# A change to a kernel

A Trainium2 kernel in raw Bass. Each change is traced through the code before it is run; then its result is given, and at the end why.

## The inputs

From the reference program:

~~~python
D_MODEL = 2048
BATCH = 1
SEQ = 256
DEPTH = 1
HEAD_DIM = 128
ATTN_WIDTH = D_MODEL // 2
N_ATTN_HEADS = ATTN_WIDTH // HEAD_DIM
CONV_WIDTH = D_MODEL - ATTN_WIDTH
CONV_GROUPS = CONV_WIDTH // HEAD_DIM
CONV_KERNEL = 31
ROT_DIM = HEAD_DIM // 4
ROPE_THETA = 500000.0
MOBA_BLOCK = 256
MOBA_TOPK = 3
Q_CHUNK = 32
D_FF = 4 * D_MODEL
FFN_CONV_KERNEL = 3
IN_COLS = 3 * ATTN_WIDTH + 2 * CONV_WIDTH
EPS = 1e-5
kernel_name = "hymba_moba_conformer_convffn"
_drawn_inputs = setup_inputs
def setup_inputs(seed: int = 0) -> dict:
    key = jax.random.key(seed)
    ks = jax.random.split(key, 16)
    f32 = jnp.float32
    nrm = lambda k, shape, s: jax.random.normal(k, shape, f32) * s
    return {
        "x": nrm(ks[0], (BATCH, SEQ, D_MODEL), 1.0),
        "norm_mix_g": 1.0 + nrm(ks[1], (DEPTH, D_MODEL), 0.02),
        "w_in": nrm(ks[2], (DEPTH, D_MODEL, IN_COLS), D_MODEL ** -0.5),
        "attn_out_g": 1.0 + nrm(ks[3], (DEPTH, ATTN_WIDTH), 0.02),
        "conv_dw_w": nrm(ks[4], (DEPTH, CONV_KERNEL, CONV_WIDTH), CONV_KERNEL ** -0.5),
        "conv_dw_b": nrm(ks[5], (DEPTH, CONV_WIDTH), 0.02),
        "conv_ln_g": 1.0 + nrm(ks[6], (DEPTH, CONV_WIDTH), 0.02),
        "conv_ln_b": nrm(ks[7], (DEPTH, CONV_WIDTH), 0.02),
        "w_out": nrm(ks[8], (DEPTH, D_MODEL, D_MODEL), D_MODEL ** -0.5),
        "norm_ffn_g": 1.0 + nrm(ks[9], (DEPTH, D_MODEL), 0.02),
        "w_up": nrm(ks[10], (DEPTH, D_MODEL, 2 * D_FF), D_MODEL ** -0.5),
        "ffn_dw_w": nrm(ks[11], (DEPTH, FFN_CONV_KERNEL, 2 * D_FF), FFN_CONV_KERNEL ** -0.5),
        "ffn_dw_b": nrm(ks[12], (DEPTH, 2 * D_FF), 0.02),
        "w_down": nrm(ks[13], (DEPTH, D_FF, D_MODEL), D_FF ** -0.5),
        "norm_final_g": 1.0 + nrm(ks[14], (D_MODEL,), 0.02),
    }
def setup_inputs(seed=0):
    import zlib
    import numpy as np
    out = dict(_drawn_inputs(seed))
    spreads = {}
    factors = {'attn_out_g': 5.025,
     'conv_dw_b': 3.365,
     'conv_ln_g': 6.344,
     'conv_ln_b': 7.953,
     'norm_ffn_g': 4.559,
     'ffn_dw_b': 4.75,
     'norm_final_g': 2.778}
    for name, (base, spread) in spreads.items():
        noise = np.random.default_rng([zlib.crc32(name.encode()), seed]).standard_normal(out[name].shape)
        drawn = base * np.exp(spread * noise) if base else spread * noise
        out[name] = __import__('jax').numpy.asarray(drawn.astype(out[name].dtype))
    for name, factor in factors.items():
        out[name] = (out[name] * factor).astype(out[name].dtype)
    return out
~~~

## The kernel

This version passes the check below. Parts that the changes do not touch are left out, as marked.

~~~python
import concourse.bass as bass
from concourse import mybir
P = 128
D_MODEL = 2048
SEQ = 256
HEAD = 128
HEADS = 8
ROT = 32
D_FF = 8192
CONV_K = 31
EPS = 1e-5
NEG = -3.0e38
KC = D_MODEL // P
TT = SEQ // P
# ... lines 15 to 18 left out
AHEAD = 3
CONV_TILES = 8
C_EARLY = 7
S_V = C_EARLY
S_QK = S_V + 4
S_CLAST = S_QK + HEADS
# ... lines 25 to 28 left out
G_SLABS = GC + 4
G_UNITS = 2 * G_SLABS
# ... lines 31 to 33 left out
TILES_IN = 2 * CONV_TILES + 2 * HEADS
T_FFN = TILES_IN + OUT_TILES
C_MIX, C_FFN, C_ATT, C_CB, C_LG, C_LB, C_CW = 0, 16, 32, 40, 48, 56, 64
C_FW = C_CW + CONV_TILES * CONV_K
C_END = C_FW + 4 * 2 * (D_FF // P)
def first_tile(slab):
    return 2 * slab if slab < S_V else 2 * (slab - 4)
def build(nc, x_t, params, rope, final_g, slabs, out):
# ... lines 42 to 51 left out
    MX = HX + KC * 512 * 4
    XT = MX + KC * 512 * 4
    X2 = XT + KC * SEQ * 4
    VV = X2 + TT * D_MODEL * 4
    QK = VV + TT * 1024 * 4
    PAR = QK + 2 * 512 * 4
    CS = PAR + (C_END * 4 + 31) // 32 * 32
    IDT = CS + 2 * SEQ * 4
    ONE = IDT + P * 4
    ROTM = ONE + P * 4
    COP = ROTM + ROT * 4
    SML = COP + 4 * SEQ * 4
    SIG = SML + 256
# ... lines 65 to 68 left out
    mixed = at("mixed", MX, [P, KC, 512], f32r)
    xn = at("xn", MX, [P, KC, SEQ])
    MXB = MX + HEADS * 512 * 4
    odd_taps = at("odd_taps", MXB, [P, SEQ])
    nrm = at("nrm", MXB + 1024, [P, 4, SEQ])
    conv = at("conv", MXB + 8192, [P, CONV_TILES, SEQ])
    x_res = at("x_res", XT, [P, KC, SEQ])
# ... lines 76 to 81 left out
    attn = at("attn", o + 4608, [P, SEQ])
    mask = at("mask", o + 5632, [P, 384])
    x2 = at("x2", X2, [P, TT, D_MODEL])
    v_tok = at("v_tok", VV, [P, TT, 1024])
    swish = at("swish", VV, [P, CONV_TILES, SEQ])
    sq = at("sq", VV, [P, 4, SEQ])
    sq_sum = at("sq_sum", VV + 4096, [P, 4, SEQ])
    junk = at("junk", VV, [P, 512])
    qk = at("qk", QK, [P, 2, 2, SEQ])
    par = at("par", PAR, [P, C_END])
    cs = at("cs", CS, [ROT, 2, SEQ])
    ident = at("ident", IDT, [P, P])
    ones = at("ones", ONE, [P, P])
    rotm = at("rotm", ROTM, [ROT, ROT])
    right_half = at("right_half", COP, [P, 4, SEQ])
    small = at("small", SML, [P, 64])
    sig = at("sig", SIG, [P, SEQ])
# ... lines 99 to 106 left out
    mhalf = small[:, 16:18]
    eps = small[:, 18:19]
    ssq = small[:, 20:28]
    rs1, rs2 = small[:, 28:30], small[:, 30:32]
# ... lines 111 to 117 stand in the diff
             "swish_ready chi_ready clo_ready res_ready x2t_done x2_copied "
             "cv_ready gate_ready act_ready act_hi act_lo down_freed "
             "fin_in fin_sq fin_pow fin_ready pad_ready x2_final").split()
    S = {n: nc.alloc_semaphore(n) for n in names}
    slab_loaded = [nc.alloc_semaphore(f"slab_loaded{i}") for i in range(RAWS)]
    x_loaded = [nc.alloc_semaphore(f"x_loaded{i}") for i in range(4)]
    out_stored = [nc.alloc_semaphore(f"out_stored{i}") for i in range(4)]
    def col(c, n=1):
        return par[:, c:c + n]
# ... lines 127 to 129 left out
        return w_lo[:, (u // 2) % RAWS, (u % 2) * UNIT:(u % 2 + 1) * UNIT]
    def raw_unit(u):
        return raw[:, (u // 2) % RAWS, (u % 2) * UNIT:(u % 2 + 1) * UNIT]
# ... lines 133 to 140 stand in the diff
                    sp.wait_ge(S["unit_done"], i * (2 * RAWS) + (2 * s + 2 - 2 * RAWS))
                    sp.dma_start(raw[:, s, :], src).then_inc(slab_loaded[s], 16)
            sp.wait_ge(S["x2t_done"], 2)
            sp.dma_start(g_row[:, :], final_g).then_inc(S["g_loaded"], 16)
            for k in range(4):
                sp.wait_ge(S["x2_final"], k + 1)
                tk, half = k // 2, k % 2
                sp.dma_start(out[tk * P:(tk + 1) * P, half * 1024:(half + 1) * 1024],
                             x2[:, tk, half * 1024:(half + 1) * 1024]).then_inc(out_stored[k], 16)
            for k in range(4):
                sp.wait_ge(out_stored[k], 16)
        @block.gpsimd
        def _(pool):
            c = [0]
            def link(ins):
                c[0] += 1
                ins.then_inc(S["consts_ready"], 1)
                pool.wait_ge(S["consts_ready"], c[0])
            nc.gpsimd.memset(ones[:, :], 1.0).then_inc(S["consts_ready"], 1)
# ... lines 160 to 176 left out
            for h in range(HEADS):
                pool.wait_ge(S["ms_ready"], h + 1)
                nc.gpsimd.tensor_tensor(r, t2, mhalf, ALU.pow).then_inc(S["pow_done"], 1)
            pool.wait_ge(S["fin_sq"], 1)
            nc.gpsimd.tensor_tensor(rs2, rs1, mhalf, ALU.pow).then_inc(S["fin_pow"], 1)
        CONSTS = 11
# ... lines 183 to 193 stand in the diff
                a.wait_ge(slab_loaded[(u // 2) % RAWS], slab_count)
                if u >= HIS:
# ... lines 196 to 204 stand in the diff
                    a.wait_ge(S["sq_added"], n)
                nc.scalar.activation(sq[:, :, :], x_res[:, q * nq:(q + 1) * nq, :], ACT.Square)\
                    .then_inc(S["squared"], 1)
            def split_x(n):
                for q in range(4):
                    a.wait_ge(S["xn_ready"], KC * n + (q + 1) * nq)
                    nc.scalar.activation(hx[:, q * nq:(q + 1) * nq, 0:SEQ], xn[:, q * nq:(q + 1) * nq, :], ACT.Copy)\
                        .then_inc(S["xhi_ready"], 1)
            def root(n):
                a.wait_ge(S["var_ready"], n + 1)
                nc.scalar.activation(nrm[:, 1, :], nrm[:, 0, :], ACT.Sqrt).then_inc(S["root_ready"], 1)
            for q in range(4):
                a.wait_ge(x_loaded[q], 16)
                squares(q, q)
            for u in range(AHEAD):
                if u == 0:
                    split_hi(0)
            root(0)
# ... lines 223 to 240 stand in the diff
                a.wait_ge(S["max_ready"], h + 1)
                nc.scalar.activation(probs[:, 0:P], scores[:, 0:P], ACT.Exp, bias=negmax[:, 0:1],
                                     accum_out=L[:, 0:1])
                nc.scalar.activation(probs[:, P:384], scores[:, P:384], ACT.Exp, bias=negmax[:, 1:2],
                                     accum_out=L[:, 1:2]).then_inc(S["exp_done"], 1)
            def copy_pt(h):
                a.wait_ge(S["pt_done"], h + 1)
                nc.scalar.activation(probs_t[:, :], DB[1][:, 0:384], ACT.Copy).then_inc(S["pt_copied"], 1)
            def square_pv(h):
                a.wait_ge(S["pv_done"], h + 1)
                for i in range(TT):
                    last = nc.scalar.activation(probs[:, i * P:(i + 1) * P], DB[2][:, i * P:(i + 1) * P], ACT.Square,
                                                scale=float(HEAD) ** -0.5, accum_out=ms[:, i:i + 1])
# ... lines 254 to 266 stand in the diff
                    for tk in range(TT):
# ... lines 268 to 313 stand in the diff
                        nc.scalar.activation(swish[:, i, :], conv[:, i, :], ACT.Silu, scale=col(C_LG + i),
                                             bias=col(C_LB + i)).then_inc(S["swish_ready"], 1)
# ... lines 316 to 329 stand in the diff
                    if not (last and ahead >= G_UNITS):
                        split_hi(U_FFN + ahead,
                                 g * (16 * G_SLABS // RAWS) + 16 * (S_FFN // RAWS + ahead // 2 // RAWS + 1),
                                 g * G_UNITS + (U_FFN + ahead - HIS + 1))
                    if k < 2 * GC:
                        copy_half(k, g * G_UNITS + (U_FFN + k + 1))
# ... lines 336 to 345 left out
            for n in range(4):
                for tk in range(TT):
                    a.wait_ge(S["down_freed"], 2 * (4 * (GROUPS - 1) + n) + tk + 1)
                    if 2 * n + tk:
                        a.wait_ge(S["fin_in"], 2 * n + tk)
                    nc.scalar.activation(junk[:, :], x2[:, tk, n * 512:(n + 1) * 512], ACT.Square,
                                         scale=float(D_MODEL) ** -0.5,
                                         accum_out=ssq[:, 4 * tk + n:4 * tk + n + 1]).then_inc(S["fin_in"], 1)
        @block.vector
        def _(v):
            chain = [0]
            def link(ins):
                chain[0] += 1
                ins.then_inc(S["dve_chain"], 1)
                v.wait_ge(S["dve_chain"], chain[0])
            def split_lo(u, ready=None):
                v.wait_ge(S["hi_ready"], u + 1 if ready is None else ready)
                nc.vector.tensor_tensor(lo_unit(u), raw_unit(u), hi_unit(u).bitcast(f32), ALU.subtract)\
                    .then_inc(S["lo_ready"], 1)
            def add_halves(out_ap, t, copied=None):
                v.wait_ge(S["half_copied"], t + 1 if copied is None else copied)
                return nc.vector.tensor_tensor(out_ap, U[t % 4][:, 0:SEQ], right_half[:, t % 4, :], ALU.add)
            def add_squares(n, q):
                v.wait_ge(S["squared"], n + 1)
                nc.vector.tensor_reduce(sq_sum[:, q, :], sq[:, :, :].rearrange("p c t -> p t c"), axis=AX.X,
                                        op=ALU.add).then_inc(S["sq_added"], 1)
            def inverse_root(n, total, width):
                link(nc.vector.tensor_scalar(nrm[:, 0, :], total, 1.0 / width, EPS, ALU.mult, ALU.add))
                v.sem_inc(S["var_ready"], 1)
                v.wait_ge(S["root_ready"], n + 1)
                link(nc.vector.reciprocal(nrm[:, 2, :], nrm[:, 1, :]))
                link(nc.vector.scalar_tensor_tensor(nrm[:, 1, :], nrm[:, 2, :], -0.5, nrm[:, 2, :],
                                                    ALU.mult, ALU.mult))
                link(nc.vector.tensor_tensor(nrm[:, 1, :], nrm[:, 1, :], nrm[:, 0, :], ALU.mult))
                link(nc.vector.scalar_tensor_tensor(nrm[:, 3, :], nrm[:, 1, :], 1.5, nrm[:, 2, :],
                                                    ALU.add, ALU.mult))
            def norm_x(n, gain):
                for c in range(KC):
                    nc.vector.scalar_tensor_tensor(xn[:, c, :], x_res[:, c, :], col(gain + c), nrm[:, 3, :],
                                                   ALU.mult, ALU.mult).then_inc(S["xn_ready"], 1)
# ... lines 386 to 395 left out
            v.wait_ge(S["consts_loaded"], 32)
            v.wait_ge(S["consts_ready"], CONSTS)
            v.wait_ge(S["sq_summed"], 1)
            inverse_root(0, DB[0][:, 0:SEQ], D_MODEL)
            norm_x(0, C_MIX)
            nc.vector.memset(glu[:, :, 0:CONV_K - 1], 0.0).then_inc(S["pad_ready"], 1)
            for u in range(AHEAD):
# ... lines 403 to 410 stand in the diff
                    if j == CONV_K:
                        v.wait_ge(S["conv_op"], k)
                        ins = nc.vector.tensor_tensor(conv[:, i, :], conv[:, i, :], odd_taps[:, :], ALU.add)
                    else:
                        acc = odd_taps[:, :] if j % 2 else conv[:, i, :]
                        win, w = glu[:, i, j:j + SEQ], col(C_CW + CONV_K * i + j)
                        if j == 0:
                            v.wait_ge(S["glu_ready"], i + 1)
                            v.wait_ge(S["pad_ready"], 1)
                            ins = nc.vector.tensor_scalar(acc, win, w, col(C_CB + i), ALU.mult, ALU.add)
                        elif j == 1:
                            ins = nc.vector.tensor_scalar(acc, win, w, None, ALU.mult)
# ... lines 423 to 429 stand in the diff
                ins = add_halves(conv[:, j, :], t)
                ins.then_inc(S["tile_freed"], 1)
                v.wait_ge(S["tile_freed"], t + 1)
                v.sem_inc(S["glu_in"], 1)
            def glu_gate(j):
# ... lines 435 to 452 stand in the diff
                nc.vector.tensor_tensor(rope_tmp[:, :, :], DB[3][0:ROT, :].rearrange("p (a t) -> p a t", a=2),
                                        cs[:, 1:2, :].to_broadcast([ROT, 2, SEQ]), ALU.mult)
                link(nc.vector.tensor_tensor(rows, rows, cs[:, 0:1, :].to_broadcast([ROT, 2, SEQ]), ALU.mult))
                nc.vector.tensor_tensor(rows, rows, rope_tmp[:, :, :], ALU.add).then_inc(S["roped"], 1)
            def row_max(h):
                v.wait_ge(S["scores_done"], h + 1)
                link(nc.vector.scalar_tensor_tensor(scores[:, :], DB[0][:, 0:384], SCALE, mask[:, :],
                                                    ALU.mult, ALU.add))
                nc.vector.tensor_reduce(t1[:, 0:1], scores[:, 0:P], axis=AX.X, op=ALU.max)
                link(nc.vector.tensor_reduce(t1[:, 1:2], scores[:, P:384], axis=AX.X, op=ALU.max))
# ... lines 463 to 554 stand in the diff
            nc.vector.memset(up[:, :, 0:2], 0.0).then_inc(S["pad_ready"], 1)
            v.wait_ge(S["pad_ready"], 2)
            G_LINKS = GC * 6
            chain_ffn = chain[0]
            def group(g, last):
                at_ = [0]
                def glink(ins):
# ... lines 562 to 571 stand in the diff
                        add_halves(u4[:, 2:2 + SEQ], k, g * (2 * GC) + (T_FFN + k + 1))\
                            .then_inc(S["tile_freed"], 1)
                        v.wait_ge(S["tile_freed"], g * (2 * GC) + (T_FREED + k + 1))
                        w = ffn_par(g, side, fc)
                        glink(nc.vector.tensor_scalar(c, u4[:, 2:2 + SEQ], w(2), w(3), ALU.mult, ALU.add))
                        glink(nc.vector.scalar_tensor_tensor(c, u4[:, 1:1 + SEQ], w(1), c, ALU.mult, ALU.add))
                        ins = nc.vector.scalar_tensor_tensor(c, u4[:, 0:SEQ], w(0), c, ALU.mult, ALU.add)
                        ins.then_inc(S["cv_ready"], 1)
                        if side == 1:
                            v.wait_ge(S["cv_ready"], g * (2 * GC) + (k + 1))
# ... lines 582 to 592 stand in the diff
                            blk = x2[:, tk, n * 512:(n + 1) * 512]
                            if n == 0:
                                v.wait_ge(S["x2_copied"], 8)
                            nc.vector.tensor_tensor(blk, DB[(2 * n + tk) % 4][:, :], blk, ALU.add)\
# ... lines 597 to 613 left out
            nc.vector.tensor_scalar(rs1, rs1, EPS, None, ALU.add).then_inc(S["fin_sq"], 1)
            v.wait_ge(S["fin_pow"], 1)
            v.wait_ge(S["g_loaded"], 16)
            for k in range(4):
                tk, c = k // 2, (k % 2) * 1024
# ... lines 619 to 622 left out
        def _(pe):
            def mm(dst, lhsT, rhs, start, stop):
                return nc.tensor.matmul(dst, lhsT, rhs, start=start, stop=stop)
            def tile_unit(u, b, src, ready=None, first_x=None, between=None):
                hi = hi_unit(u).rearrange("p (k e) -> p k e", e=P)
                lo = lo_unit(u).rearrange("p (k e) -> p k e", e=P)
                ready = u + 1 if ready is None else ready
                pe.wait_ge(S["hi_ready"], ready)
                for k in range(KC):
                    if first_x is not None and k % 4 == 0:
                        pe.wait_ge(S["xlo_ready"], first_x + k // 4 + 1)
                    last = mm(U[b][:, :], hi[:, k, :], src[:, k, :], k == 0, False)
# ... lines 635 to 638 left out
                for k in range(KC):
                    last = mm(U[b][:, 0:SEQ], lo[:, k, :], src[:, k, 0:SEQ], False, k == KC - 1)
                last.then_inc(S["unit_done"], 1)
            def token_unit(u, banks, src, chunks, first, final, ready=None, need=None):
                hi = hi_unit(u).rearrange("p (k e) -> p k e", e=512)
                lo = lo_unit(u).rearrange("p (k e) -> p k e", e=512)
                ready = u + 1 if ready is None else ready
                pe.wait_ge(S["hi_ready"], ready)
                for tk in range(TT):
                    for i, c in enumerate(chunks):
# ... lines 649 to 652 left out
                        last = mm(banks[tk][:, :], xl, hi[:, i, :], False, False)
                last.then_inc(S["hi_used"], 1)
                pe.wait_ge(S["lo_ready"], ready)
                for tk in range(TT):
                    for i, c in enumerate(chunks):
                        xh = src[:, c, tk * P:(tk + 1) * P]
# ... lines 659 to 672 stand in the diff
                pe.wait_ge(S["roped"], h + 1)
                q, k = qk[:, h % 2, 0, :], qk[:, h % 2, 1, :]
                mm(DB[0][:, 0:P], q[:, 0:P], k[:, 0:P], True, True)
                mm(DB[0][:, P:384], q[:, P:SEQ], k[:, :], True, True).then_inc(S["scores_done"], 1)
            def probs_transpose(h):
                pe.wait_ge(S["exp_done"], h + 1)
                for b in range(3):
                    last = nc.tensor.transpose(DB[1][:, b * P:(b + 1) * P], probs[:, b * P:(b + 1) * P],
                                               ident[:, :])
# ... lines 682 to 689 stand in the diff
                mm(DB[2][:, P:SEQ], probs_t[:, 2 * P:], v_tok[:, 1, cols], False, True).then_inc(S["pv_done"], 1)
# ... lines 691 to 699 stand in the diff
                    if t >= 4:
# ... lines 701 to 712 stand in the diff
            for j in range(C_EARLY):
                pair(j, None)
            for n in range(4):
# ... lines 716 to 723 left out
            for n in range(8):
                for i in range(2):
                    u = 2 * (S_OUT + n) + i
                    hi = hi_unit(u).rearrange("p (k d e) -> p k d e", d=4, e=P)
                    lo = lo_unit(u).rearrange("p (k d e) -> p k d e", d=4, e=P)
                    c0 = (n // 4) * 8 + 4 * i
                    if n < 4:
# ... lines 731 to 771 stand in the diff
                    if not (isinstance(g, int) and g == 0 and k < 4):
                        pe.wait_ge(S["tile_freed"], g * (2 * GC) + (TILES_IN + k - 3))
                    tile_unit(U_FFN + k, k % 4, hx, g * G_UNITS + (U_FFN + k + 1),
                              first_x=4 if isinstance(g, int) and g == 0 and k == 0 else None)
                for n in range(4):
                    if isinstance(g, int) and g == 0:
                        if n == 0:
                            pe.wait_ge(S["x2_copied"], 8)
# ... lines 780 to 794 left out
def kernel(x, norm_mix_g, w_in, attn_out_g, conv_dw_w, conv_dw_b, conv_ln_g, conv_ln_b, w_out, norm_ffn_g,
# ... lines 796 to 800 left out
    x_t = np.ascontiguousarray(x.T.reshape(KC, P, SEQ).transpose(1, 0, 2))
# ... lines 802 to 815 left out
    both = w_up.reshape(KC, P, 2, GROUPS, GC, P).transpose(3, 4, 1, 2, 0, 5)
# ... lines 817 to 820 left out
    params = np.empty((P, C_END), np.float32)
# ... lines 822 to 833 left out
    rope = np.stack([np.cos(ang), np.sin(ang)], 1).astype(np.float32)
    rope = np.ascontiguousarray(np.concatenate([rope, rope], 0))
# ... lines 836 to 842 left out
~~~

## The check

Each version is built for the chip and then run in the instruction-level simulator with its race detector on. The run must end, and the outputs must be finite and agree with the reference within bounds. A version can fail by a data race, a semaphore race, a deadlock, NaN or inf, wrong values, a read of memory that it has not written, or a refusal by the build. The simulator fills memory that was never written with NaN and refuses most reads of bytes that still belong to an earlier tile.

## Change 1, to the kernel above

~~~diff
--- before.py
+++ after.py
@@ -111,7 +111,7 @@
     bank = [nc.alloc_psum_tensor(f"bank{i}", [P, 512], f32) for i in range(8)]
     U, DB = bank[:4], bank[4:]
     names = ("x_loaded consts_loaded g_loaded out_stored consts_ready hi_ready hi_used lo_ready unit_done "
-             "half_copied tile_freed squared sq_added sq_summed var_ready root_ready rstd_ready xn_ready "
+             "half_copied half_added tile_freed squared sq_added sq_summed var_ready root_ready rstd_ready xn_ready "
              "xhi_ready xlo_ready dve_chain glu_in sig_ready glu_ready conv_op v_ready "
              "qk_ready roped rope_done scores_done max_ready exp_done pt_done pt_copied pv_done pv_sq ms_ready "
              "pow_done an_ready at_done ahi_ready alo_ready mean_done centered csq_done cvar_done y_ready "
@@ -133,8 +133,15 @@
     with nc.Block() as block:
         @block.sync
         def _(sp):
+            nq = KC // 4
+            for q in range(4):
+                sp.dma_start(x_res[:, q * nq:(q + 1) * nq, :], x_t[:, q * nq:(q + 1) * nq, :])\
+                    .then_inc(x_loaded[q], 16)
+            sp.dma_start(par[:, :], params).then_inc(S["consts_loaded"], 16)
             for s in range(RAWS):
                 sp.dma_start(raw[:, s, :], slabs[s, :, :]).then_inc(slab_loaded[s], 16)
+                if s == 0:
+                    sp.dma_start(cs[:, :, :], rope).then_inc(S["consts_loaded"], 16)
             with sp.Fori(1, SLABS // RAWS) as i:
                 for s in range(RAWS):
                     src = slabs[bass.ds(i * RAWS + s, 1), :, :].rearrange("a p n -> p (a n)")
@@ -183,11 +190,6 @@
         @block.scalar
         def _(a):
             nq = KC // 4
-            for q in range(4):
-                a.dma_start(x_res[:, q * nq:(q + 1) * nq, :], x_t[:, q * nq:(q + 1) * nq, :])\
-                    .then_inc(x_loaded[q], 16)
-            a.dma_start(par[:, :], params).then_inc(S["consts_loaded"], 16)
-            a.dma_start(cs[:, :, :], rope).then_inc(S["consts_loaded"], 16)
             def split_hi(u, slab_count=None, before=None):
                 if slab_count is None:
                     slab_count, before = 16 * ((u // 2) // RAWS + 1), u - HIS + 1
@@ -196,9 +198,9 @@
                     a.wait_ge(S["hi_used"], before)
                     a.wait_ge(S["lo_ready"], before)
                 nc.scalar.activation(hi_unit(u), raw_unit(u), ACT.Copy).then_inc(S["hi_ready"], 1)
-            def copy_half(t, done):
+            def copy_half(t, done, banks=U):
                 a.wait_ge(S["unit_done"], done)
-                nc.scalar.activation(right_half[:, t % 4, :], U[t % 4][:, SEQ:], ACT.Copy)\
+                nc.scalar.activation(right_half[:, t % 4, :], banks[t % 4][:, SEQ:], ACT.Copy)\
                     .then_inc(S["half_copied"], 1)
             def squares(q, n):
                 if n >= 1:
@@ -223,18 +225,7 @@
             split_x(0)
             for u in range(1, AHEAD):
                 split_hi(u)
-            def glu_slab(s, j, h=None):
-                u, t = 2 * s, first_tile(s)
-                split_hi(u + AHEAD)
-                copy_half(t, u + 1)
-                if h is not None:
-                    softmax_exp(h)
-                split_hi(u + 1 + AHEAD)
-                if h is not None:
-                    copy_pt(h)
-                copy_half(t + 1, u + 2)
-                if h is not None:
-                    square_pv(h)
+            def sigmoid(j):
                 a.wait_ge(S["glu_in"], j + 1)
                 nc.scalar.activation(sig[:, :], conv[:, j, :], ACT.Sigmoid).then_inc(S["sig_ready"], 1)
             def softmax_exp(h):
@@ -254,13 +245,30 @@
                 last.then_inc(S["pv_sq"], 1)
             def attn_hi(h):
                 a.wait_ge(S["at_done"], h + 1)
-                nc.scalar.activation(mixed[:, h, 0:SEQ], DB[2][:, SEQ:512], ACT.Copy, scale=col(C_ATT + h))\
+                nc.scalar.activation(mixed[:, h, 0:SEQ], DB[3][:, 0:SEQ], ACT.Copy, scale=col(C_ATT + h))\
                     .then_inc(S["ahi_ready"], 1)
+            def pair(s, h, j=None):
+                u, t = 2 * s, first_tile(s)
+                split_hi(u + AHEAD)
+                copy_half(t, u + 1)
+                if j is not None:
+                    sigmoid(j)
+                if h is not None:
+                    softmax_exp(h)
+                    copy_pt(h)
+                if h is not None and h >= 1:
+                    attn_hi(h - 1)
+                split_hi(u + 1 + AHEAD)
+                copy_half(t + 1, u + 2)
+                if h is not None:
+                    square_pv(h)
             for j in range(C_EARLY):
-                glu_slab(j, j)
+                pair(j, None, j - 1 if j >= 1 else None)
             for n in range(4):
                 u = 2 * (S_V + n)
                 split_hi(u + AHEAD)
+                if n == 0:
+                    sigmoid(C_EARLY - 1)
                 split_hi(u + 1 + AHEAD)
                 if n % 2 == 1:
                     a.wait_ge(S["unit_done"], u + 2)
@@ -268,46 +276,15 @@
                         nc.scalar.activation(v_tok[:, tk, (n // 2) * 512:(n // 2 + 1) * 512],
                                              DB[(n // 2) * 2 + tk][:, :], ACT.Copy).then_inc(S["v_ready"], 1)
             for h in range(HEADS):
-                s = S_QK + h
-                u, t = 2 * s, first_tile(s)
-                split_hi(u + AHEAD)
-                copy_half(t, u + 1)
-                if h >= 2:
-                    attn_hi(h - 2)
-                if h >= 1:
-                    softmax_exp(h - 1)
-                split_hi(u + 1 + AHEAD)
-                if h >= 1:
-                    copy_pt(h - 1)
-                copy_half(t + 1, u + 2)
-                if h >= 1:
-                    square_pv(h - 1)
-            s = S_CLAST
-            u, t = 2 * s, first_tile(s)
-            split_hi(u + AHEAD)
-            copy_half(t, u + 1)
-            attn_hi(HEADS - 2)
-            softmax_exp(HEADS - 1)
-            split_hi(u + 1 + AHEAD)
-            copy_pt(HEADS - 1)
-            copy_half(t + 1, u + 2)
-            square_pv(HEADS - 1)
-            a.wait_ge(S["glu_in"], CONV_TILES)
-            nc.scalar.activation(sig[:, :], conv[:, CONV_TILES - 1, :], ACT.Sigmoid).then_inc(S["sig_ready"], 1)
+                pair(S_QK + h, h - 1 if h >= 1 else None)
+            pair(S_CLAST, HEADS - 1)
             for n in range(8):
                 u = 2 * (S_OUT + n)
                 split_hi(u + AHEAD)
                 if n == 0:
                     attn_hi(HEADS - 1)
-                split_hi(u + 1 + AHEAD)
-                for k in range(4):
-                    copy_half(TILES_IN + 4 * n + k, u + 2)
-                if n >= 4:
-                    a.wait_ge(S["res_ready"], 4 * (n + 1))
-                    squares(n - 4, 4 + n - 4)
-                if n == 3:
-                    a.wait_ge(S["centered"], 1)
-                    nc.scalar.activation(swish[:, :, :], conv[:, :, :], ACT.Square).then_inc(S["csq_done"], 1)
+                    sigmoid(CONV_TILES - 1)
+                if n == 2:
                     root(1)
                     a.wait_ge(S["y_ready"], 1)
                     for i in range(CONV_TILES):
@@ -316,14 +293,29 @@
                     a.wait_ge(S["swish_ready"], CONV_TILES)
                     nc.scalar.activation(mixed[:, HEADS:, 0:SEQ], swish[:, :, :], ACT.Copy)\
                         .then_inc(S["chi_ready"], 1)
+                split_hi(u + 1 + AHEAD)
+                if n == 1:
+                    a.wait_ge(S["centered"], 1)
+                    nc.scalar.activation(swish[:, :, :], conv[:, :, :], ACT.Square).then_inc(S["csq_done"], 1)
+                for k in range(4):
+                    if n >= 1:
+                        a.wait_ge(S["res_ready"], 4 * (n - 1) + k + 1)
+                    copy_half(TILES_IN + 4 * n + k, u + 2, U if n % 2 == 0 else DB)
+                if 4 <= n < 7:
+                    a.wait_ge(S["res_ready"], 4 * (n + 1))
+                    squares(n - 4, n)
+            a.wait_ge(S["sq_added"], 7)
+            for k in range(4):
+                a.wait_ge(S["res_ready"], 4 * 7 + k + 1)
+                nc.scalar.activation(sq[:, k, :], x_res[:, 3 * nq + k, :], ACT.Square).then_inc(S["squared"], 1)
             root(2)
-            split_x(1)
-            for i in range(8):
-                tk = 1 - i // 4
-                a.wait_ge(S["x2t_done"], 2)
-                src = (DB if tk == 0 else U)[i % 4]
-                nc.scalar.activation(x2[:, tk, (i % 4) * 512:(i % 4 + 1) * 512], src[:, :], ACT.Copy)\
-                    .then_inc(S["x2_copied"], 1)
+            for tk in (1, 0):
+                a.wait_ge(S["x2t_done"], 2 - tk)
+                for i in range(4):
+                    nc.scalar.activation(x2[:, tk, i * 512:(i + 1) * 512], (DB if tk == 0 else U)[i][:, :],
+                                         ACT.Copy).then_inc(S["x2_copied"], 1)
+                if tk == 1:
+                    split_x(1)
             def group(g, last):
                 for k in range(G_UNITS):
                     ahead = k + AHEAD
@@ -403,8 +395,9 @@
                 split_lo(u)
             taps = [0]
             OPS = CONV_K + 1
-            def conv_ops(n):
-                for k in range(taps[0], min(taps[0] + n, CONV_TILES * OPS)):
+            def conv_ops(n, tiles=CONV_TILES):
+                until = max(taps[0], min(taps[0] + n, tiles * OPS))
+                for k in range(taps[0], until):
                     i, j = divmod(k, OPS)
                     if k >= 2:
                         v.wait_ge(S["conv_op"], k - 1)
@@ -423,7 +416,7 @@
                         else:
                             ins = nc.vector.scalar_tensor_tensor(acc, win, w, acc, ALU.mult, ALU.add)
                     ins.then_inc(S["conv_op"], 1)
-                taps[0] = min(taps[0] + n, CONV_TILES * OPS)
+                taps[0] = until
             def glu_value(j, t):
                 add_halves(glu[:, j, CONV_K - 1:], t).then_inc(S["tile_freed"], 1)
             def glu_gate_in(j, t):
@@ -435,18 +428,18 @@
                 v.wait_ge(S["sig_ready"], j + 1)
                 nc.vector.tensor_tensor(glu[:, j, CONV_K - 1:], glu[:, j, CONV_K - 1:], sig[:, :], ALU.mult)\
                     .then_inc(S["glu_ready"], 1)
-            def attn_norm(h):
+            def attn_mean_square(h):
                 v.wait_ge(S["pv_sq"], h + 1)
                 link(nc.vector.reciprocal(rL, L))
                 link(nc.vector.tensor_tensor(t1, rL, rL, ALU.mult))
                 link(nc.vector.tensor_tensor(t1, t1, ms, ALU.mult))
                 nc.vector.tensor_scalar(t2, t1, EPS, None, ALU.add).then_inc(S["ms_ready"], 1)
+            def attn_scale(h):
                 v.wait_ge(S["pow_done"], h + 1)
                 link(nc.vector.tensor_tensor(f, rL, r, ALU.mult))
                 for i in range(TT):
-                    ins = nc.vector.tensor_scalar(attn[:, i * P:(i + 1) * P], DB[2][:, i * P:(i + 1) * P],
-                                                  f[:, i:i + 1], None, ALU.mult)
-                    ins.then_inc(S["an_ready"], 1)
+                    nc.vector.tensor_scalar(attn[:, i * P:(i + 1) * P], DB[2][:, i * P:(i + 1) * P],
+                                            f[:, i:i + 1], None, ALU.mult).then_inc(S["an_ready"], 1)
             def rope_rows(h):
                 rows = qk[0:ROT, h % 2, :, :]
                 v.wait_ge(S["rope_done"], h + 1)
@@ -463,92 +456,95 @@
                 nc.vector.tensor_scalar(negmax, t1, -1.0, None, ALU.mult).then_inc(S["max_ready"], 1)
             def attn_lo(h):
                 v.wait_ge(S["ahi_ready"], h + 1)
-                nc.vector.scalar_tensor_tensor(mixed[:, h, SEQ:], DB[2][:, SEQ:512], col(C_ATT + h),
+                nc.vector.scalar_tensor_tensor(mixed[:, h, SEQ:], DB[3][:, 0:SEQ], col(C_ATT + h),
                                                mixed[:, h, 0:SEQ].bitcast(f32), ALU.mult, ALU.subtract)\
                     .then_inc(S["alo_ready"], 1)
             for j in range(C_EARLY):
                 u, t = 2 * j, first_tile(j)
+                glu_value(j, t)
+                if j >= 1:
+                    glu_gate(j - 1)
                 split_lo(u + AHEAD)
-                conv_ops(6 if j >= 1 else 0)
-                glu_value(j, t)
+                conv_ops(6, j)
+                glu_gate_in(j, t + 1)
                 split_lo(u + 1 + AHEAD)
-                conv_ops(7 if j >= 1 else 0)
-                glu_gate_in(j, t + 1)
-                glu_gate(j)
+                conv_ops(7, j)
             for n in range(4):
                 u = 2 * (S_V + n)
                 split_lo(u + AHEAD)
-                conv_ops(8)
+                if n == 0:
+                    glu_gate(C_EARLY - 1)
+                conv_ops(8, C_EARLY)
                 split_lo(u + 1 + AHEAD)
-                conv_ops(8)
-            for h in range(HEADS):
+                conv_ops(8, C_EARLY)
+            for h in range(HEADS + 1):
                 s = S_QK + h
                 u, t = 2 * s, first_tile(s)
+                conv_ops(2, C_EARLY)
                 if h >= 2:
-                    attn_norm(h - 2)
-                split_lo(u + AHEAD)
+                    attn_mean_square(h - 2)
                 if h >= 1:
                     rope_rows(h - 1)
-                conv_ops(4)
-                add_halves(qk[:, h % 2, 0, :], t).then_inc(S["tile_freed"], 1)
+                if h < HEADS:
+                    add_halves(qk[:, h % 2, 0, :], t).then_inc(S["tile_freed"], 1)
+                else:
+                    glu_value(CONV_TILES - 1, t)
                 if h >= 1:
                     row_max(h - 1)
                 if h >= 2:
+                    attn_scale(h - 2)
+                split_lo(u + AHEAD)
+                conv_ops(5, C_EARLY)
+                if h >= 2:
                     attn_lo(h - 2)
                 split_lo(u + 1 + AHEAD)
-                conv_ops(4)
-                add_halves(qk[:, h % 2, 1, :], t + 1).then_inc(S["tile_freed"], 1)
-            s, h = S_CLAST, HEADS - 1
-            u, t = 2 * s, first_tile(s)
-            attn_norm(h - 1)
-            split_lo(u + AHEAD)
-            rope_rows(h)
-            conv_ops(4)
-            glu_value(CONV_TILES - 1, t)
-            row_max(h)
-            attn_lo(h - 1)
-            split_lo(u + 1 + AHEAD)
-            conv_ops(4)
-            glu_gate_in(CONV_TILES - 1, t + 1)
-            glu_gate(CONV_TILES - 1)
-            def out_tile(t, d, done):
-                v.wait_ge(S["half_copied"], t + 1)
-                link(nc.vector.tensor_tensor(right_half[:, t % 4, :], right_half[:, t % 4, :], x_res[:, d, :],
-                                             ALU.add))
-                nc.vector.tensor_tensor(x_res[:, d, :], U[t % 4][:, 0:SEQ], right_half[:, t % 4, :], ALU.add)\
-                    .then_inc(S["res_ready"], 1)
+                conv_ops(5, C_EARLY)
+                if h < HEADS:
+                    add_halves(qk[:, h % 2, 1, :], t + 1).then_inc(S["tile_freed"], 1)
+                else:
+                    glu_gate_in(CONV_TILES - 1, t + 1)
             for n in range(8):
                 u = 2 * (S_OUT + n)
+                banks = U if n % 2 == 0 else DB
                 if n == 0:
-                    attn_norm(HEADS - 1)
+                    attn_mean_square(HEADS - 1)
+                    attn_scale(HEADS - 1)
                 split_lo(u + AHEAD)
                 if n == 0:
                     attn_lo(HEADS - 1)
-                if n < 3:
+                    glu_gate(CONV_TILES - 1)
                     conv_ops(12)
-                split_lo(u + 1 + AHEAD)
-                if n < 3:
-                    conv_ops(CONV_TILES * OPS if n == 2 else 12)
-                for k in range(4):
-                    out_tile(TILES_IN + 4 * n + k, 4 * (n % 4) + k, None)
-                if n == 3:
+                if n == 1:
                     v.wait_ge(S["mean_done"], 1)
-                    link(nc.vector.tensor_scalar(nrm[:, 2, :], DB[0][:, 0:SEQ], 1.0 / (CONV_TILES * P), None,
+                    link(nc.vector.tensor_scalar(nrm[:, 2, :], U[0][:, 0:SEQ], 1.0 / (CONV_TILES * P), None,
                                                  ALU.mult))
                     nc.vector.tensor_tensor(conv[:, :, :], conv[:, :, :],
                                             nrm[:, 2:3, :].to_broadcast([P, CONV_TILES, SEQ]), ALU.subtract)\
                         .then_inc(S["centered"], 1)
+                if n == 2:
                     v.wait_ge(S["cvar_done"], 1)
-                    inverse_root(1, DB[1][:, 0:SEQ], CONV_TILES * P)
+                    inverse_root(1, DB[0][:, 0:SEQ], CONV_TILES * P)
                     nc.vector.tensor_tensor(conv[:, :, :], conv[:, :, :],
                                             nrm[:, 3:4, :].to_broadcast([P, CONV_TILES, SEQ]), ALU.mult)\
                         .then_inc(S["y_ready"], 1)
+                split_lo(u + 1 + AHEAD)
+                if n == 0:
+                    conv_ops(CONV_TILES * OPS)
+                if n == 3:
                     v.wait_ge(S["chi_ready"], 1)
                     nc.vector.tensor_tensor(mixed[:, HEADS:, SEQ:], swish[:, :, :],
                                             mixed[:, HEADS:, 0:SEQ].bitcast(f32), ALU.subtract)\
                         .then_inc(S["clo_ready"], 1)
-                if n >= 4:
-                    add_squares(4 + n - 4, n - 4)
+                for k in range(4):
+                    v.wait_ge(S["half_copied"], TILES_IN + 4 * n + k + 1)
+                    nc.vector.tensor_tensor(right_half[:, k, :], right_half[:, k, :], x_res[:, 4 * (n % 4) + k, :],
+                                            ALU.add).then_inc(S["half_added"], 1)
+                for k in range(4):
+                    v.wait_ge(S["half_added"], 4 * n + k + 1)
+                    nc.vector.tensor_tensor(x_res[:, 4 * (n % 4) + k, :], banks[k][:, 0:SEQ], right_half[:, k, :],
+                                            ALU.add).then_inc(S["res_ready"], 1)
+                if 4 <= n < 7:
+                    add_squares(n, n - 4)
             v.wait_ge(S["sq_summed"], 2)
             inverse_root(2, DB[0][:, 0:SEQ], D_MODEL)
             norm_x(1, C_FFN)
@@ -562,10 +558,10 @@
                     at_[0] += 1
                     ins.then_inc(S["dve_chain"], 1)
                     v.wait_ge(S["dve_chain"], g * G_LINKS + (chain_ffn + at_[0]))
-                for k in range(G_UNITS):
-                    ahead = k + AHEAD
+                def split_ahead(ahead):
                     if not (last and ahead >= G_UNITS):
                         split_lo(U_FFN + ahead, g * G_UNITS + (U_FFN + ahead + 1))
+                for k in range(G_UNITS):
                     if k < 2 * GC:
                         side, fc = k % 2, k // 2
                         u4, c = up[:, k % 4, :], cv[:, k % 4, :]
@@ -582,11 +578,15 @@
                             v.wait_ge(S["gate_ready"], g * GC + (fc + 1))
                             glink(nc.vector.tensor_tensor(act32[:, fc % 2, :], gate[:, :], c, ALU.mult))
                             v.sem_inc(S["act_ready"], 1)
+                        split_ahead(k + AHEAD)
+                        if side == 1:
                             v.wait_ge(S["act_hi"], g * GC + (fc + 1))
                             nc.vector.tensor_tensor(act[:, fc, SEQ:], act32[:, fc % 2, :],
                                                     act[:, fc, 0:SEQ].bitcast(f32), ALU.subtract)\
                                 .then_inc(S["act_lo"], 1)
-                    elif k % 2 == 1:
+                        continue
+                    split_ahead(k + AHEAD)
+                    if k % 2 == 1:
                         n = (k - 2 * GC) // 2
                         v.wait_ge(S["unit_done"], g * G_UNITS + (U_FFN + k + 1))
                         for tk in range(TT):
@@ -659,14 +659,21 @@
                         last = mm(banks[tk][:, :], xh, lo[:, i, :], False, final and i == len(chunks) - 1)
                 last.then_inc(S["unit_done"], 1)
             def sum_squares(n):
-                for q in range(4):
-                    pe.wait_ge(S["sq_added"], 4 * n + q + 1)
-                    last = mm(DB[0][:, 0:SEQ], ones[:, :], sq_sum[:, q, :], q == 0, q == 3)
+                parts = [sq_sum[:, q, :] for q in range(4 if n == 0 else 3)]
+                parts += [sq[:, k, :] for k in range(4 if n == 1 else 0)]
+                for q, part in enumerate(parts):
+                    if q < 3 or n == 0:
+                        pe.wait_ge(S["sq_added"], 4 * n + q + 1)
+                    else:
+                        pe.wait_ge(S["squared"], 7 + q - 2)
+                    last = mm(DB[0][:, 0:SEQ], ones[:, :], part, q == 0, q == len(parts) - 1)
                 last.then_inc(S["sq_summed"], 1)
             pe.wait_ge(S["consts_ready"], CONSTS)
             sum_squares(0)
             def rope_mm(h):
                 pe.wait_ge(S["tile_freed"], first_tile(S_QK + h) + 2)
+                if h >= 2:
+                    pe.wait_ge(S["alo_ready"], h - 1)
                 mm(DB[3][0:ROT, :], rotm[:, :], qk[0:ROT, h % 2, :, :].rearrange("p a t -> p (a t)"), True, True)\
                     .then_inc(S["rope_done"], 1)
             def scores_mm(h):
@@ -682,8 +689,6 @@
                 last.then_inc(S["pt_done"], 1)
             def pv_mm(h):
                 pe.wait_ge(S["pt_copied"], h + 1)
-                if h >= 1:
-                    pe.wait_ge(S["alo_ready"], h)
                 cols = slice(h * HEAD, (h + 1) * HEAD)
                 mm(DB[2][:, 0:P], probs_t[:, 0:P], v_tok[:, 0, cols], True, True)
                 mm(DB[2][:, P:SEQ], probs_t[:, P:2 * P], v_tok[:, 0, cols], True, False)
@@ -691,9 +696,13 @@
             def attn_transpose(h):
                 pe.wait_ge(S["an_ready"], 2 * (h + 1))
                 for i in range(TT):
-                    last = nc.tensor.transpose(DB[2][:, SEQ + i * P:SEQ + (i + 1) * P], attn[:, i * P:(i + 1) * P],
+                    last = nc.tensor.transpose(DB[3][:, i * P:(i + 1) * P], attn[:, i * P:(i + 1) * P],
                                                ident[:, :])
                 last.then_inc(S["at_done"], 1)
+            def middle(h):
+                probs_transpose(h)
+                if h >= 1:
+                    attn_transpose(h - 1)
             def pair(s, h):
                 for i in range(2):
                     u, t = 2 * s + i, first_tile(s) + i
@@ -701,12 +710,10 @@
                         pe.wait_ge(S["tile_freed"], t - 3)
                     between = None
                     if h is not None and h >= 0:
-                        between = (lambda: rope_mm(h)) if i == 0 else (lambda: probs_transpose(h))
+                        between = (lambda: rope_mm(h)) if i == 0 else (lambda: middle(h))
                     tile_unit(u, t % 4, hx, first_x=0 if u == 0 else None, between=between)
                     if h is not None and h >= 0:
                         if i == 0:
-                            if h >= 1:
-                                attn_transpose(h - 1)
                             scores_mm(h)
                         else:
                             pv_mm(h)
@@ -731,41 +738,54 @@
                         pe.wait_ge(S["alo_ready"], 4 * (i + 1))
                     else:
                         pe.wait_ge(S["clo_ready"], 1)
+                    banks = U if n % 2 == 0 else DB
+                    if n == 2 and i == 0:
+                        pe.wait_ge(S["centered"], 1)
+                    if n == 3 and i == 0:
+                        pe.wait_ge(S["var_ready"], 2)
                     pe.wait_ge(S["hi_ready"], u + 1)
                     for k in range(4):
                         if i == 0:
                             if n == 0:
                                 pe.wait_ge(S["tile_freed"], TILES_IN - 3 + k)
+                            elif n == 1:
+                                pe.wait_ge(S["alo_ready"], HEADS)
                             else:
-                                pe.wait_ge(S["res_ready"], 4 * (n - 1) + k + 1)
+                                pe.wait_ge(S["res_ready"], 4 * (n - 2) + k + 1)
                         for c in range(4):
-                            last = mm(U[k][:, :], hi[:, c, k, :], mixed[:, c0 + c, :], i == 0 and c == 0, False)
+                            last = mm(banks[k][:, :], hi[:, c, k, :], mixed[:, c0 + c, :], i == 0 and c == 0, False)
                     last.then_inc(S["hi_used"], 1)
                     pe.wait_ge(S["lo_ready"], u + 1)
                     for k in range(4):
                         for c in range(4):
-                            last = mm(U[k][:, 0:SEQ], lo[:, c, k, :], mixed[:, c0 + c, 0:SEQ], False,
+                            last = mm(banks[k][:, 0:SEQ], lo[:, c, k, :], mixed[:, c0 + c, 0:SEQ], False,
                                       i == 1 and c == 3)
                     last.then_inc(S["unit_done"], 1)
                     if n == 0 and i == 0:
                         attn_transpose(HEADS - 1)
-                if n == 3:
-                    pe.wait_ge(S["conv_op"], CONV_TILES * (CONV_K + 1))
-                    for c in range(CONV_TILES):
-                        last = mm(DB[0][:, 0:SEQ], ones[:, :], conv[:, c, :], c == 0, c == CONV_TILES - 1)
-                    last.then_inc(S["mean_done"], 1)
-                    pe.wait_ge(S["csq_done"], 1)
-                    for c in range(CONV_TILES):
-                        last = mm(DB[1][:, 0:SEQ], ones[:, :], swish[:, c, :], c == 0, c == CONV_TILES - 1)
-                    last.then_inc(S["cvar_done"], 1)
-            sum_squares(1)
-            for tk in (1, 0):
-                for d in range(KC):
-                    if tk == 0 and d == 0:
-                        pe.wait_ge(S["var_ready"], 3)
+                    if n == 1 and i == 0:
+                        pe.wait_ge(S["conv_op"], CONV_TILES * (CONV_K + 1))
+                        pe.wait_ge(S["res_ready"], 1)
+                        for c in range(CONV_TILES):
+                            last = mm(U[0][:, 0:SEQ], ones[:, :], conv[:, c, :], c == 0, c == CONV_TILES - 1)
+                        last.then_inc(S["mean_done"], 1)
+                    if n == 2 and i == 0:
+                        pe.wait_ge(S["csq_done"], 1)
+                        pe.wait_ge(S["res_ready"], 5)
+                        for c in range(CONV_TILES):
+                            last = mm(DB[0][:, 0:SEQ], ones[:, :], swish[:, c, :], c == 0, c == CONV_TILES - 1)
+                        last.then_inc(S["cvar_done"], 1)
+            def to_tokens(tk, chunks):
+                for d in chunks:
                     last = nc.tensor.transpose((DB if tk == 0 else U)[d // 4][:, (d % 4) * P:(d % 4 + 1) * P],
                                                x_res[:, d, tk * P:(tk + 1) * P], ident[:, :])
-                last.then_inc(S["x2t_done"], 1)
+                return last
+            pe.wait_ge(S["res_ready"], 28)
+            to_tokens(1, range(12))
+            sum_squares(1)
+            to_tokens(1, range(12, KC)).then_inc(S["x2t_done"], 1)
+            pe.wait_ge(S["var_ready"], 3)
+            to_tokens(0, range(KC)).then_inc(S["x2t_done"], 1)
             pe.wait_ge(S["x2_copied"], 4)
             def group(g):
                 for k in range(2 * GC):
~~~

### Trace

1. The hunks, in order.
- Names: adds `half_added`.
- SP: takes over the loads of `x_res`, `par` and `cs`; ACT drops them.
- ACT `copy_half`: gains `banks`.
- ACT `glu_slab` becomes `sigmoid` plus `pair`; `attn_hi` reads DB[3][:,0:256] instead of the upper half of DB[2].
- ACT output loop: U/DB alternation, centred squares at n=1, root and Silu at n=2, squares for n=4..6, then four single-chunk squares; the x2 copies are reordered.
- DVE: `conv_ops` gains a tile cap; gates are delayed; `attn_norm` is split in two; `attn_lo` reads DB[3]; output adds go in two passes; the layer norm is spread over n=1..3; FFN splits are reordered.
- PE: `sum_squares` has seven parts for n=1; `rope_mm` gains an `alo_ready` wait and `pv_mm` loses one; the transpose targets DB[3]; the output loop alternates banks; `to_tokens` starts before `sum_squares(1)`.

2. Loads. Each `x_loaded[q]` still has one DMA of 16. `consts_loaded` has two DMAs and its printed wait is 32, the full total, so no partial count can satisfy it. `cs` is queued behind slab 0, which depends on nothing.

3. Gates. Can `conv_ops` run a tile whose gate has not been issued? At j=0 the cap is 0 tiles; at j=1, `glu_gate(0)` precedes `conv_ops(6, 1)`; at V n=0, `glu_gate(6)` precedes cap 7. Tile 7 is run only after `glu_gate(7)` at output n=0. `until = max(taps[0], ...)` keeps the count monotone. Reuse of `sig`: sigmoid(j+1) waits `glu_in` j+2, raised after a completed add that follows gate(j) on DVE. Each tile reads gated data only.

4. Does removing the `alo_ready` wait in `pv_mm` expose DB[2]? For head 1, `middle(1)` runs `attn_transpose(0)`, which waits `an_ready` 2. Both `attn_scale(0)` reads of DB[2] precede that, and ACT's square precedes `pv_sq`, which DVE awaited. For head 7 the same wait is 14. DB[2] is free.

5. DB[3] is now shared by rope and transpose. `attn_transpose(h-1)` waits for `attn_scale(h-1)`, issued after `rope_rows(h)` on in-order DVE. `rope_mm(2)` waits `alo_ready` 1, covering attn_hi(0) and attn_lo(0); `rope_mm(7)` waits 6. Head 1 has no earlier transpose to protect. The last transpose waits `an_ready` 16, behind attn_lo(6). No overlap.

6. Can the head pipeline block? For head 1 on slab S_QK+2: ACT copies tile t once PE has passed `rope_mm(1)`; DVE does rope_rows, the add and row_max; ACT does exp; PE transposes probs; DVE's attn_scale(0) releases attn_transpose(0); ACT's attn_hi follows; DVE's attn_lo needs `ahi_ready` only. Each wait points at an earlier item on the other queues. HIS and RAWS are defined on omitted lines, so the slot distance is not decided here.

7. Output banks. n=1 enters DB after `alo_ready` 8, which follows row_max(7), copy_pt(7), attn_scale(7) and both DB[3] reads. The mean goes to U[0] after `res_ready` 1, when n=0, k=0 has been read. n=2 waits `centered`. The variance goes to DB[0] after `res_ready` 5; n=3 waits `var_ready` 2. For n=2..7, bank k waits `res_ready` 4*(n-2)+k+1; at n=7 that is 21..24. These all hold.

8. Layer norm order. ACT n=1 issues both splits, then waits `centered`; PE gives `mean_done` between its two units. ACT n=2 waits `var_ready`, needing `cvar_done`, which needs `csq_done` from ACT n=1. `swish` is overwritten by squares only after `res_ready` 20, behind DVE's `clo` read at n=3. `mixed` over `conv` is written after all Silus. No cycle is found.

9. Two-pass adds. `half_added` reaches 4n+k+1 in order, 32 at the end. ACT reuses `right_half` slot k at `res_ready` 4(n-1)+k+1, after the DVE read. Closed.

10. Square counts. `squared` is 4 after the first norm, 7 after n=6, then 8..11. PE asks `sq_added` 5, 6, 7 and then `7 + q - 2` = 8, 9, 10, 11 for q=3..6. Counts agree, and `sq` is reused only after `sq_added` 7.

11. Which bank does that sum write? `last = mm(DB[0][:, 0:SEQ], ones[:, :], part, q == 0, ...)`. The last output pass, n=7, is odd, so its four results stand in DB[0..3]. After it, PE waits `res_ready` 28, meaning only that n=0..6 were added. `to_tokens(1, range(12))` writes U[0..2], which n=6 has released. `sum_squares(1)` follows; its q=0 wait is `sq_added` 5, which DVE gives at n=4. Is anything protecting DB[0] of n=7?

12. The n=7 reads of DB[0] are ACT `copy_half(TILES_IN + 28, ..., DB)` on columns 256..511 and the DVE add on columns 0..255. The copy starts only once `unit_done` reaches the end of n=7; the add waits for that copy and gives `res_ready` 29. PE has no wait above 28 before its q=0 matmul, and q=1, 2 wait `sq_added` 6 and 7, both raised by n=6. The first wait implying `res_ready` 29 is `squared` 8 at q=3, after three matmuls into DB[0]. The twelve transposes take time, but they are no ordering. The q=0 matmul starts a new group over columns DVE may still have to read; ACT's read of the same bank is also a PSUM bank conflict, which the Trainium skill says different addresses do not avoid.

13. Remaining places. Chunks 12..15 are transposed after `squared` 11, hence after all `res_ready`. `to_tokens(0)` waits `var_ready` 3, after DVE's read of DB[0]. U is copied at `x2t_done` 1, DB at 2. The FFN reorder keeps act_ready ahead of act_hi, and `G_LINKS` is unchanged.

14. The finding is the unordered PE write to DB[0] in `sum_squares(1)` against n=7's ACT and DVE reads. It holds on every schedule as a missing order; corrupted values for output chunk 12 would depend on timing. The forecast is a data race.

Verdict before the run: it fails with a data race (chance of passing: 6 in 100).

### Result

The version failed with a data race.

~~~text
PsumBankConflict: PSUM bank conflict (core 0): Activation READ(bank4) and the earlier PE WRITE(bank4) both use PSUM bank 4, partitions 0-31, and nothing orders them: the earlier instruction is PE instruction #1851 and engine Activation is only synchronized with PE instructions through #1836.
Prior Instruction I-5644 :  PE Matmult wait:S[sq_added]>=7 out=[dt.float32@bank4_set:[[512, 128], [1, 256]]] in=[dt.float32@sq_sum_70_set+512:[[1024, 128], [1, 256]], dt.float32@ones_76_set:[[128, 128], [1, 128]]] start_tensor_calc=False stop_tensor_calc=False tile_size=(128, 128) tile_position=(0, 0) 
Current Instruction I-737 : ACT Activation wait:S[unit_done]>=56 out=[dt.float32@right_half_78_set:[[1024, 128], [1, 256]]] in=[dt.float32@bank4_set+256:[[512, 128], [1, 256]], 0, 1, 0] func=ActivationFunctionType.Copy  update:S[half_copied]++1
~~~

## Trying a fix

Steps 11 and 12 found this. Bank 4 is `DB[0]`: the PE write waiting `sq_added` 7 is q=2 in `sum_squares(1)`, and ACT's read waiting `unit_done` 56 is the `copy_half` of n=7, k=0. PE needs `res_ready` 29 first, which keeps the early U transposes.

~~~diff
--- before.py
+++ after.py
@@ -783,4 +783,5 @@
             pe.wait_ge(S["res_ready"], 28)
             to_tokens(1, range(12))
+            pe.wait_ge(S["res_ready"], 29)
             sum_squares(1)
             to_tokens(1, range(12, KC)).then_inc(S["x2t_done"], 1)
~~~

`res_ready` 29 is raised by the DVE add that reads `DB[0]` after awaiting ACT's copy, so both readers precede the q=0 matmul. DVE and ACT reach that add from `unit_done` of n=7 and earlier `res_ready` counts, without needing `sq_summed`, so no cycle arises. Banks `DB[1]` to `DB[3]` are written only after `var_ready` 3. The main risk is a second fault the first one hid, in the head pipeline or in the reordered FFN behind left-out lines. Chance of passing: 85 in 100.

The patched version passed the check.

The pass confirms that the wait on `res_ready` 29 orders both readers of DB[0] before q=0, and that no second fault shows in the simulator; the patched version was not run on a chip. The patch cures the fault. It gives up only the start of the first three sum matmuls before n=7's first tile is read; the twelve early transposes stay ahead of it. The same wait inside `sum_squares`, before q=0 when n is 1, would serve equally.

## Why change 1 failed

The rule is the one in the Trainium skill's PSUM page: a TensorE write and another engine's access to one bank and quadrant must be ordered, disjoint columns included.

Before the change the output loop used only U, for n=7 too. DB[0] last held the layer norm's mean, which DVE had read by n=3, so `sum_squares(1)` needed no wait on n=7's readers.

On a chip the run could fail if the accesses meet in time: the skill gives a hardware error and wrong reads for a collision, and the sums could replace chunk 12's result before the add (not run).

The trace in hindsight. Steps 11 and 12 decided it, and they hold. The recounts hold too: `squared` 8..11 for q=3..6, `sq_added` 5..7, `res_ready` 21..24 for n=7's entry. The message names ACT's copy, the bank conflict that step 12 gave beside DVE's add; the add is not named. Step 12's remark on the twelve transposes is borne out: they ordered nothing. Step 6 left HIS and RAWS open, on left-out lines; the patched version keeps those values and passes in the simulator. No second fault was named.

To carry over. When output tiles start alternating between two bank sets, check each later writer of a bank against the last pass that used it. The write must be ordered after every read of the last tile in that bank, directly or through other waits. Here `res_ready` 29 gives that order for DB[0], and 28 does not.
